# A change to a kernel

A Trainium2 kernel in Tile for eight cores. Each change is traced through the code before it is run; then its result is given, and at the end why.

## The inputs

From the reference program:

~~~python
D_MODEL = 1024
BATCH = 1
SEQ = 256
DEPTH = 1
HEAD_DIM = 128
H_DELTA = D_MODEL // HEAD_DIM
DK_DELTA = HEAD_DIM
DV_DELTA = HEAD_DIM
CONV_WIDTH = 4
CHUNK = 64
H_DIFF = D_MODEL // HEAD_DIM
DH_DIFF = HEAD_DIM // 2
DV_DIFF = HEAD_DIM
Q_BLOCK = 128
N_BUCKETS = 32
MAX_DISTANCE = 128
N_EXPERTS = 32
TOP_K = 4
D_FF = D_MODEL
SWIGLU_LIMIT = 7.0
SWIGLU_ALPHA = 1.702
EXPERT_BLOCK = 256
EPS = 1e-6
W_DELTA_QK = H_DELTA * DK_DELTA
W_DELTA_V = H_DELTA * DV_DELTA
W_DIFF_QK = H_DIFF * 2 * DH_DIFF
W_DIFF_V = H_DIFF * DV_DIFF
CONV_CH = 2 * W_DELTA_QK + W_DELTA_V
IN_SPLITS = (W_DELTA_QK, W_DELTA_QK, W_DELTA_V, W_DELTA_V, H_DELTA, H_DELTA,
             W_DIFF_QK, W_DIFF_QK, W_DIFF_V, D_MODEL, D_MODEL)
D_IN = sum(IN_SPLITS)
kernel_name = 'hybrid_gdn_diffattn_moe_block'
_drawn_inputs = setup_float32
def setup_float32(seed: int = 0) -> dict:
    key = jax.random.key(0)
    ks = jax.random.split(key, 24)
    def nrm(k, shape, scale):
        return scale * jax.random.normal(k, shape, jnp.float32)
    dt = jnp.exp(jax.random.uniform(ks[5], (DEPTH, H_DELTA), jnp.float32, math.log(1e-3), math.log(1e-1)))
    return {
        'x': nrm(ks[0], (BATCH, SEQ, D_MODEL), 1.0),
        'g_mix': 1.0 + nrm(ks[1], (DEPTH, D_MODEL), 0.02),
        'w_in': nrm(ks[2], (DEPTH, D_MODEL, D_IN), D_MODEL ** -0.5),
        'b_gate': nrm(ks[3], (DEPTH, 2, D_MODEL), 0.1),
        'conv_w': nrm(ks[4], (DEPTH, CONV_WIDTH, CONV_CH), CONV_WIDTH ** -0.5),
        'a_log': jnp.log(jax.random.uniform(ks[6], (DEPTH, H_DELTA), jnp.float32, 1.0, 16.0)),
        'dt_bias': dt + jnp.log(-jnp.expm1(-dt)),
        'g_delta_out': 1.0 + nrm(ks[7], (DEPTH, DV_DELTA), 0.02),
        'q_norm': 1.0 + nrm(ks[8], (DEPTH, DH_DIFF), 0.02),
        'k_norm': 1.0 + nrm(ks[9], (DEPTH, DH_DIFF), 0.02),
        'lambda_q1': nrm(ks[10], (DEPTH, DH_DIFF), 0.1),
        'lambda_k1': nrm(ks[11], (DEPTH, DH_DIFF), 0.1),
        'lambda_q2': nrm(ks[12], (DEPTH, DH_DIFF), 0.1),
        'lambda_k2': nrm(ks[13], (DEPTH, DH_DIFF), 0.1),
        'g_subln': 1.0 + nrm(ks[14], (DEPTH, DV_DIFF), 0.02),
        'rel_bias': nrm(ks[15], (N_BUCKETS, H_DIFF), 0.5),
        'w_o': nrm(ks[16], (DEPTH, D_MODEL, D_MODEL), D_MODEL ** -0.5),
        'g_ffn': 1.0 + nrm(ks[17], (DEPTH, D_MODEL), 0.02),
        'w_router': nrm(ks[18], (DEPTH, D_MODEL, N_EXPERTS), D_MODEL ** -0.5),
        'b_router': nrm(ks[19], (DEPTH, N_EXPERTS), 0.01),
        'w_up': nrm(ks[20], (DEPTH, N_EXPERTS, D_MODEL, 2 * D_FF), D_MODEL ** -0.5),
        'b_up': nrm(ks[21], (DEPTH, N_EXPERTS, 2 * D_FF), 0.02),
        'w_down': nrm(ks[22], (DEPTH, N_EXPERTS, D_FF, D_MODEL), D_FF ** -0.5),
        'b_down': nrm(ks[23], (DEPTH, N_EXPERTS, D_MODEL), 0.02),
    }
def setup_float32(seed=0):
    import zlib
    import numpy as np
    out = dict(_drawn_inputs(seed))
    spreads = {}
    factors = {'lambda_q1': 5.385, 'b_up': 5.65, 'b_down': 6.483, 'g_delta_out': 3.145}
    for name, (base, spread) in spreads.items():
        noise = np.random.default_rng([zlib.crc32(name.encode()), seed]).standard_normal(out[name].shape)
        drawn = base * np.exp(spread * noise) if base else spread * noise
        out[name] = __import__('jax').numpy.asarray(drawn.astype(out[name].dtype))
    for name, factor in factors.items():
        out[name] = (out[name] * factor).astype(out[name].dtype)
    return out
def setup_inputs():
    return {k: jnp.asarray(v).astype(jnp.bfloat16) for k, v in setup_float32(0).items()}
~~~

## The kernel

This version passes the check below. Parts that the changes do not touch are left out, as marked.

~~~python
from contextlib import ExitStack
import numpy as np
import ml_dtypes
import concourse.bass as bass
from concourse import mybir
BF = mybir.dt.bfloat16
HF = mybir.dt.float16
F32 = mybir.dt.float32
A = mybir.AluOpType
ACT = mybir.ActivationFunctionType
AX = mybir.AxisListType
ET = mybir.EngineType
EPS = 1e-6
ALL = [list(range(8))]
SEQ = ["m", "d", "m", "m", "b", "f", "d", "m", "b", "f", "d", "m", "f", "d", "m", "m", "r", "f", "f", "f",
 "mqfl", "mqfl", "mqvfl", "mvqfl", "mvqfgl", "mvqfg", "mvqfg", "mvqfg", "mvqfg", "mvqfgg", "mfgg", "mfgg", "mfgg", "mfgg", "fgg",
 "mf", "mf", "f", "m"]
CAP = 64
GATE = 23
NWARM = 12
def input_shard_spec():
    a = ("core_a", "core_b", "hbm")
    return {
        "w_up": (None, a, None, None),
        "w_down": (None, a, None, None),
        "b_up": (None, a, None),
        "b_down": (None, a, None),
        "w_o": (None, a, None),
        "a_log": (None, a),
        "dt_bias": (None, a),
        "rel_bias": (None, a),
    }
def _pack(cols):
    off, o = {}, 0
    for k, v in cols.items():
        off[k] = (o, o + v.shape[1])
        o += v.shape[1]
    return np.concatenate([np.asarray(v, np.float32) for v in cols.values()], 1).astype(np.float16), off
def _consts():
    i = np.arange(128)
    j, q = i[:, None], i[None, :]
    keep, mixc = {}, {}
    keep["ones"] = np.ones((128, 128))
    keep["su"] = (j < q).astype(np.float32)
    keep["sel16"] = (j % 16 == np.arange(16)[None, :]).astype(np.float32)
    for t in range(2):
        keep[f"selr{t}"] = (t * 16 + j % 16 == np.arange(32)[None, :]).astype(np.float32)
    keep["iota"] = np.broadcast_to(np.arange(1, CAP + 1)[None, :], (128, CAP))
    mixc["J"] = np.eye(128)[::-1]
    for n, s in enumerate([1, 2, 4, 8]):
        mixc[f"m{n}"] = -((j // (2 * s) == q // (2 * s)) & (j % (2 * s) < s) & (q % (2 * s) >= s)).astype(np.float32)
    mixc["tri"] = (j <= q).astype(np.float32)
    n = np.arange(256)
    nf = np.maximum(n, 1).astype(np.float32)
    large = 16 + (np.log(nf / np.float32(16)) / np.float32(np.log(8.0)) * np.float32(16)).astype(np.int32)
    bucket = np.where(n < 16, n, np.minimum(large, 31))
    oh = np.zeros((32, 384), np.float32)
    for m in range(256):
        oh[bucket[255 - m], m] = 1
    s4 = np.zeros((4, 4, CAP), np.float32)
    for k in range(4):
        s4[k, k, :] = 1
    bf = ml_dtypes.bfloat16
    return _pack(keep), _pack(mixc), oh.astype(bf), s4.reshape(4, 4 * CAP).astype(bf), np.eye(128).astype(np.float16)
def kernel(tc, ins, outs):
    nc = tc.nc
    V, S, T, G, SP = nc.vector, nc.scalar, nc.tensor, nc.gpsimd, nc.sync
    out = outs[0]
    (ck, koff), (cm, moff), coh, cs4, cid = _consts()
    h_k = nc.inline_tensor(ck, name="cst_k")
    h_m = nc.inline_tensor(cm, name="cst_m")
    h_oh = nc.inline_tensor(coh, name="cst_oh")
    h_s4 = nc.inline_tensor(cs4, name="cst_s4")
    h_id = nc.inline_tensor(cid, name="cst_id")
    def dep(a, b):
        tc.add_manual_dep(
            a.ins, b.ins.name,
            mybir.DependencyInfo(mybir.DependencyClass.Sync, mybir.DependencyReason.DATA), reason="order")
    with ExitStack() as st:
        cp = st.enter_context(tc.sbuf_pool(name="cp", bufs=1))
        wp = st.enter_context(tc.sbuf_pool(name="wp", bufs=28))
        cur = [cp]
        ps = st.enter_context(tc.psum_pool(name="ps", bufs=1))
        def sb(shape, dt, name, tag=None, bufs=None):
            return cur[0].tile(shape, dt, name=name, tag=tag or name, bufs=bufs)
        def x4(shape, dt, name):
            return cp.tile(shape, dt, name=name, tag="x4", bufs=2)
        def big(shape, dt, name):
            return wp.tile(shape, dt, name=name, tag="w")
        def bank(shape, dt, name, tag="b", bufs=8):
            return ps.tile(shape, dt, name=name, tag=tag, bufs=bufs)
        CK = sb([128, ck.shape[1]], HF, "CK")
        ident = sb([128, 128], HF, "ident")
        identb = sb([128, 128], BF, "identb")
        xo = sb([32, 1024], BF, "xo")
        bup = sb([128, 2048], BF, "bup")
        bdn = sb([4, 1024], BF, "bdn")
        s4 = sb([128, 4, CAP], BF, "s4")
        rowT = sb([128, 40], F32, "rowT")
        hgf = sb([128, 8, 128], F32, "hgf")
        hgb = hgf[:].rearrange("p a f -> p (a f)").bitcast(BF).rearrange("p (q t f) -> p q t f", q=4, t=2)
        hgw = sb([128, 2, 32], F32, "hgw")
        x2r = sb([128, 256], F32, "x2r")
        hrowf = sb([128, 128], F32, "hrowf")
        hrow = hrowf[:].bitcast(BF)
        wrow = sb([32, 32], F32, "wrow")
        wrg = sb([128, 8, 32], F32, "wrg")
        wr = sb([128, 8, 32], BF, "wr")
        epsT = sb([128, 1], F32, "epsT")
        gfk = sb([128, 8], BF, "gfk")
        ones = sb([128, 128], HF, "ones")
        br = sb([32, 32], BF, "br")
        mst = ExitStack()
        cur[0] = mst.enter_context(tc.sbuf_pool(name="mx", bufs=1))
        def ckc(n):
            a, b = koff[n]
            return CK[:, a:b]
        nm_ = cm.shape[1]
        CM = sb([128, nm_ + 5 * 128], HF, "CM")
        for n, o in (("tri1", 0), ("bd", 1), ("m4", 2), ("m5", 3), ("m6", 4)):
            moff[n] = (nm_ + o * 128, nm_ + o * 128 + 128)
        def cc(n):
            a, b = moff[n]
            return CM[:, a:b]
        def build_masks():
            G.memset(cc("tri1"), 1.0)
            G.memset(CM[:, nm_ + 128:], 0.0)
            for n, w, v in (("bd", 64, 1.0), ("m6", 64, -1.0), ("m5", 32, -1.0), ("m4", 16, -1.0)):
                for p in range(0, 128, 64 if n == "bd" else 2 * w):
                    c = moff[n][0] + p + (0 if n == "bd" else w)
                    G.memset(CM[p:p + w, c:c + w], v)
        triw = CM[:, moff["tri"][0]:moff["tri"][0] + 256]
        x_sb = x4([128, 2, 1024], BF, "x_sb")
        rows = sb([8, 128], BF, "rows")
        for t in range(2):
            SP.dma_start(out=x_sb[:, t, :], in_=ins["x"][0, t * 128:(t + 1) * 128, :])
        S.dma_start(out=ident[:], in_=h_id[:])
        S.dma_start(out=rows[0:8, :], in_=ins["g_mix"].rearrange("o (k c) -> (o k) c", k=8))
        pid = nc.partition_id()
        rowsB = sb([14, 128], BF, "rowsB")
        wib = [big([128, 2, 8, 128], BF, f"wi{i}") for i in range(5)]
        wi = [wib[i // 2][:, i % 2] for i in range(9)]
        offs = [1024, 0, 2048, 5136, 4112, 6160, 3072, 7184, 8208]
        w3 = ins["w_in"][0].rearrange("(k p) c -> p k c", p=128)
        wba = sb([128, 8, 16], BF, "wba")
        cw = ins["conv_w"][0]
        chain = []
        def load_wi(i):
            d = SP.dma_start(out=wi[i], in_=w3[:, :, bass.ds(pid * 128 + offs[i], 128)])
            if len(chain) >= 3:
                dep(d, chain[-3])
            chain.append(d)
        rowsC = sb([12, 128], BF, "rowsC")
        adt = sb([128, 2], BF, "adt")
        lmb = sb([1, 4, 64], BF, "lmb")
        rb = sb([32, 1], BF, "rb")
        oh = sb([32, 384], BF, "oh")
        wo = sb([128, 1024], BF, "wo")
        S.preload_act_table_set("natural_log_exp_and_others")
        load_wi(0)
        for g in (1, 0, 2):
            G.dma_start(out=rowsC[4 * g:4 + 4 * g, :], in_=cw[:, bass.ds(pid * 128 + g * 1024, 128)])
        SP.dma_start(out=wba[:], in_=w3[:, :, 4096:4112])
        G.dma_start(out=adt[:, 0:1], in_=ins["a_log"][:, :].partition_broadcast(128)[:, 0, :])
        G.dma_start(out=adt[:, 1:2], in_=ins["dt_bias"][:, :].partition_broadcast(128)[:, 0, :])
        SP.dma_start(out=CM[:, 0:nm_], in_=h_m[:])
        build_masks()
        G.dma_start(out=rb[:], in_=ins["rel_bias"][:, :])
        load_wi(3)
        G.dma_start(out=oh[:], in_=h_oh[:])
# ... lines 171 to 203 left out
        def wpiece(shape, name, i):
            if i < 28 or i >= 36:
                return wp.tile(shape, BF, name=name, tag="w")
            return sh["wp2"].tile(shape, BF, name=name, tag="w2")
# ... lines 208 to 231 left out
        def bulk_all(e):
            for _ in bulk(e):
                pass
# ... lines 235 to 240 left out
        qkg = sb([128, 2], F32, "qkg")
        gs8 = sb([128, 1], F32, "gs8")
        hT = x4([128, 8, 256], HF, "hT")
        ss = sb([128, 2], F32, "ss")
# ... lines 245 to 249 left out
        G1 = sb([128, 256], F32, "G1")
        G2 = sb([128, 256], F32, "G2")
        def f1(name, bufs=5):
            return sb([128, 256], F32, name, tag="f1", bufs=bufs)
        def sig_steps(o, z):
            S.activation(o, z, ACT.Exp, scale=-1.0)
            yield
            S.activation(o, o, ACT.Ln, bias=1.0)
            S.activation(o, o, ACT.Exp, scale=-1.0)
            yield
        def sig(o, z):
            for _ in sig_steps(o, z):
                pass
        def rsq(dst, src, scale):
            S.activation(dst, src, ACT.Ln, bias=epsT[:, 0:1], scale=scale)
            S.activation(dst, dst, ACT.Exp, scale=-0.5)
        def proj(dst, i):
            for k in range(8):
                T.matmul(dst, lhsT=wi[i][:, k, :], rhs=hT[:, k, :], start=(k == 0), stop=(k == 7))
                if k == 3:
                    yield
        def conv(g):
            pc = bank([128, 256], F32, f"pc{g}")
            for j in range(4):
                T.matmul(pc[:], lhsT=dg[:, g * 4 + j, :], rhs=xpad[:, g, j:j + 256], start=(j == 0), stop=(j == 3))
            return pc
        def ev(c, dst, src):
            if c == 0:
                V.tensor_copy(dst, src)
            else:
                S.copy(dst, src)
        def main():
# ... lines 282 to 294 left out
            for t in range(2):
                S.activation(jk[:], x_sb[:, t, :], ACT.Square, accum_out=ss[:, t:t + 1])
            rsq(rs[:], ss[:], 1.0 / 1024)
            for k in range(2):
# ... lines 299 to 325 left out
            V.tensor_scalar(zk[:], pc[:], -40.0, None, A.max)
            th = f1("thk")
            sig(th[:], zk[:])
            yield
            sk = f1("sk")
            V.tensor_tensor(sk[:], th[:], zk[:], A.mult)
            sq = sb([128, 256], BF, "sqk")
            S.activation(sq[:], sk[:], ACT.Square)
            pn = bank([128, 256], F32, "pnk")
            T.matmul(pn[:], lhsT=ones[:], rhs=sq[:], start=True, stop=True)
            yield
            rn = f1("rnk")
            rsq(rn[:], pn[:], 1.0)
            yield
            kn = sb([128, 256], HF, "kn")
            V.tensor_tensor(kn[:], sk[:], rn[:], A.mult)
            sh["kn"] = kn
            pkk = bank([128, 3, 128], F32, "pkk")
            T.matmul(pkk[:, 0:2, :], lhsT=kn[:, 0:128], rhs=kn[:], start=True, stop=True)
            T.matmul(pkk[:, 2, :], lhsT=kn[:, 128:256], rhs=kn[:, 128:256], start=True, stop=True)
            yield
            E = sh["E"]
            AT = sb([128, 3, 128], HF, "AT")
            V.tensor_tensor(AT[:], pkk[:], E[:], A.mult)
            sh["AT"] = AT
            ATm = sb([128, 7, 2, 128], HF, "ATm")
            for n in range(3):
                V.tensor_tensor(ATm[:, n], AT[:, 0:3:2, :], cc(f"m{n}").unsqueeze(1).to_broadcast([128, 2, 128]), A.mult)
            for n in range(3, 7):
                G.tensor_tensor(ATm[:, n], AT[:, 0:3:2, :], cc(f"m{n}").unsqueeze(1).to_broadcast([128, 2, 128]), A.mult)
            TTc, Tc = [None, None], [None, None]
            for c in range(2):
                pP = bank([128, 128], F32, f"pP0{c}")
                T.matmul(pP[:], lhsT=ident[:], rhs=ident[:], start=True, stop=False)
                T.matmul(pP[:], lhsT=ATm[:, 0, c, :], rhs=ident[:], start=False, stop=True)
                TTc[c] = sb([128, 128], HF, f"TT0{c}", tag=f"TT{c}", bufs=2)
                V.tensor_tensor(TTc[c][:], ident[:], ATm[:, 0, c, :], A.add)
                Tc[c] = sb([128, 128], HF, f"T0{c}", tag=f"T{c}", bufs=2)
                ev(c, Tc[c][:], pP[:])
            yield
            for n in range(1, 7):
                IP = [None, None]
                for c in range(2):
                    pP = bank([128, 128], F32, f"pP{n}{c}")
                    T.matmul(pP[:], lhsT=ident[:], rhs=ident[:], start=True, stop=False)
                    T.matmul(pP[:], lhsT=ATm[:, n, c, :], rhs=Tc[c][:], start=False, stop=True)
                    IP[c] = sb([128, 128], HF, f"IP{n}{c}", tag=f"IP{c}", bufs=2)
                    ev(c, IP[c][:], pP[:])
                yield
                for c in range(2):
                    p2 = bank([128, 2, 128], F32, f"pT{n}{c}")
                    if n < 6:
                        T.matmul(p2[:, 0, :], lhsT=TTc[c][:], rhs=IP[c][:], start=True, stop=True)
                        Tc[c] = sb([128, 128], HF, f"T{n}{c}", tag=f"T{c}", bufs=2)
                    T.matmul(p2[:, 1, :], lhsT=IP[c][:], rhs=TTc[c][:], start=True, stop=True)
                    TTc[c] = sb([128, 128], HF, f"TT{n}{c}", tag=f"TT{c}", bufs=2)
                    if n < 6:
                        ev(c, Tc[c][:], p2[:, 0, :])
                    ev(c, TTc[c][:], p2[:, 1, :])
                yield
            v2, nA, QKT = sh["v2"], sh["nA"], sh["QKT"]
            ww = sb([128, 2, 128], HF, "ww")
            BT = sb([128, 128], HF, "BT")
            pw1 = bank([128, 2, 128], F32, "pw1")
            T.matmul(pw1[:, 0, :], lhsT=TTc[0][:], rhs=v2[:, 0, :], start=True, stop=True)
            T.matmul(pw1[:, 1, :], lhsT=nA[:], rhs=TTc[1][:], start=True, stop=True)
            S.copy(BT[:], pw1[:, 1, :])
            V.tensor_copy(ww[:, 0, :], pw1[:, 0, :])
            pw2 = bank([128, 128], F32, "pw2")
            T.matmul(pw2[:], lhsT=TTc[1][:], rhs=v2[:, 1, :], start=True, stop=False)
            yield
            T.matmul(pw2[:], lhsT=BT[:], rhs=ww[:, 0, :], start=False, stop=True)
            V.tensor_copy(ww[:, 1, :], pw2[:])
            po = bank([128, 256], F32, "po")
            T.matmul(po[:], lhsT=ww[:, 0, :], rhs=QKT[:, 0:2, :], start=True, stop=False)
            yield
            T.matmul(po[:, 128:256], lhsT=ww[:, 1, :], rhs=QKT[:, 2, :], start=False, stop=True)
            so = sb([128, 256], BF, "so")
            S.activation(so[:], po[:], ACT.Square)
            og1 = f1("og1")
            V.tensor_tensor(og1[:], po[:], G1[:], A.mult)
            pno = bank([128, 256], F32, "pno")
            T.matmul(pno[:], lhsT=ones[:], rhs=so[:], start=True, stop=True)
            yield
            rno = f1("rno")
            rsq(rno[:], pno[:], 1.0 / 128)
            yield
            V.tensor_tensor(og1[:], og1[:], rno[:], A.mult)
            mixT = sb([128, 256], HF, "mixT")
            V.tensor_tensor(mixT[:], og1[:], sh["od"][:], A.add)
            part = x4([128, 2, 1024], HF, "part")
            for t in range(2):
                for h in range(2):
                    px = bank([128, 512], F32, f"px{t}{h}")
                    T.matmul(px[:], lhsT=mixT[:, t * 128:(t + 1) * 128], rhs=wo[:, h * 512:(h + 1) * 512], start=True, stop=True)
                    ev(h, part[:, t, h * 512:(h + 1) * 512], px[:])
            sh["part"] = part
        def decay():
            pba = bank([128, 2, 16], F32, "pba")
            for t in range(2):
                for k in range(8):
                    T.matmul(pba[:, t, :], lhsT=hT[:, k, t * 128:(t + 1) * 128], rhs=wba[:, k, :], start=(k == 0), stop=(k == 7))
            adf = sb([128, 2], F32, "adf")
            V.tensor_copy(adf[:], adt[:])
            ba = sb([128, 2, 2], F32, "ba")
            for t in range(2):
                V.tensor_scalar(ba[:, t, :].unsqueeze(2), pba[:, t].rearrange("p (b h) -> p b h", b=2)[:, :, bass.ds(pid, 1)], rs[:, t:t + 1], None, A.mult)
            beta = sb([128, 2], F32, "beta")
            av = sb([128, 2], F32, "av")
            nu = sb([128, 4], F32, "nu")
            gg = sb([128, 2], F32, "gg")
            ea = sb([128, 1], F32, "ea")
            S.activation(ea[:], adf[:, 0:1], ACT.Exp)
            V.tensor_scalar(av[:], ba[:, :, 1], adf[:, 1:2], None, A.add)
            V.tensor_scalar(nu[:, 2:4], ba[:, :, 0], -1.0, 40.0, A.mult, A.min)
            V.scalar_tensor_tensor(nu[:, 0:2], av[:], -1.0, av[:], A.mult, A.min)
            S.activation(nu[:], nu[:], ACT.Exp)
            S.activation(nu[:], nu[:], ACT.Ln, bias=1.0)
            S.activation(beta[:], nu[:, 2:4], ACT.Exp, scale=-1.0)
            yield
            V.scalar_tensor_tensor(gg[:], av[:], 0.0, nu[:, 0:2], A.max, A.add)
            V.tensor_scalar(gg[:], gg[:], ea[:, 0:1], -1.0, A.mult, A.mult)
            gh = sb([128, 2, 2], HF, "gh")
            V.tensor_copy(gh[:, 0, :], gg[:])
            V.tensor_tensor(gh[:, 1, :], gg[:], gh[:, 0, :], A.subtract)
            pg = bank([128, 260], F32, "pg")
            for i in range(2):
                T.matmul(pg[:, 0:256], lhsT=gh[:, i, 0:1].to_broadcast([128, 128]), rhs=triw[:], start=(i == 0), stop=False)
                T.matmul(pg[:, 128:256], lhsT=gh[:, i, 1:2].to_broadcast([128, 128]), rhs=triw[:, 0:128], start=False, stop=False)
            for i in range(2):
                T.matmul(pg[:, 256:257], lhsT=triw[:, 0:128], rhs=gh[:, i, 0:1], start=False, stop=False)
                T.matmul(pg[:, 257:258], lhsT=ones[:], rhs=gh[:, i, 0:1], start=False, stop=False)
                T.matmul(pg[:, 257:258], lhsT=triw[:, 0:128], rhs=gh[:, i, 1:2], start=False, stop=(i == 1))
            yield
            gcc = sb([128, 2], F32, "gcc")
            V.tensor_copy(gcc[:], pg[:, 256:258])
            E = sb([128, 3, 128], F32, "E")
            sh["E"] = E
            V.tensor_scalar(E[:, 0:2, :].rearrange("p a b -> p (a b)"), pg[:, 0:256], gcc[:, 0:1], 0.0, A.subtract, A.min)
            V.tensor_scalar(E[:, 2, :], pg[:, 128:256], gcc[:, 1:2], 0.0, A.subtract, A.min)
            S.activation(E[:], E[:], ACT.Exp)
            yield
            V.scalar_tensor_tensor(E[:, 0, :], E[:, 0, :], beta[:, 0:1], triw[:, 0:128], A.mult, A.mult)
            V.tensor_scalar(E[:, 1, :], E[:, 1, :], beta[:, 0:1], None, A.mult)
            V.scalar_tensor_tensor(E[:, 2, :], E[:, 2, :], beta[:, 1:2], triw[:, 0:128], A.mult, A.mult)
            yield
        def qch():
            pjq = bank([128, 256], F32, "pjq")
            yield from proj(pjq[:], 1)
            yield
            V.tensor_tensor(xpad[:, 0, 3:259], pjq[:], rsb[:], A.mult)
            pc = conv(0)
            yield
            z = f1("zq")
            V.tensor_scalar(z[:], pc[:], -40.0, None, A.max)
            th = f1("thq")
            yield from sig_steps(th[:], z[:])
            V.tensor_tensor(th[:], th[:], z[:], A.mult)
            sq = sb([128, 256], BF, "sqq")
            S.activation(sq[:], th[:], ACT.Square)
            yield
            pn = bank([128, 256], F32, "pnq")
            T.matmul(pn[:], lhsT=ones[:], rhs=sq[:], start=True, stop=True)
            rn = f1("rnq")
            rsq(rn[:], pn[:], 1.0)
            yield
            qn = sb([128, 256], HF, "qn")
            V.tensor_tensor(qn[:], th[:], rn[:], A.mult)
            yield
            pkq = bank([128, 3, 128], F32, "pkq")
            kn = sh["kn"]
            T.matmul(pkq[:, 0:2, :], lhsT=kn[:, 0:128], rhs=qn[:], start=True, stop=True)
            T.matmul(pkq[:, 2, :], lhsT=kn[:, 128:256], rhs=qn[:, 128:256], start=True, stop=True)
            yield
            QKT = sb([128, 3, 128], HF, "QKT")
            V.scalar_tensor_tensor(QKT[:], pkq[:], 128 ** -0.5, sh["E"][:], A.mult, A.mult)
            sh["QKT"] = QKT
        def vch():
            pj = bank([128, 256], F32, "pjv")
            yield from proj(pj[:], 2)
            yield
            V.tensor_tensor(xpad[:, 2, 3:259], pj[:], rsb[:], A.mult)
            pc = conv(2)
            yield
            z = f1("zv")
            V.tensor_scalar(z[:], pc[:], -40.0, None, A.max)
            th = f1("thv")
            yield from sig_steps(th[:], z[:])
            sv = sb([128, 256], HF, "sv")
            V.tensor_tensor(sv[:], th[:], z[:], A.mult)
            yield
            v2 = sb([128, 2, 128], HF, "v2")
            nA = sb([128, 128], HF, "nA")
            pv = bank([128, 3, 128], HF, "pv")
            for t in range(2):
                T.transpose(out=pv[:, t, :], in_=sv[:, t * 128:(t + 1) * 128], identity=ident[:])
            T.transpose(out=pv[:, 2, :], in_=sh["AT"][:, 1, :], identity=ident[:])
            yield
            V.tensor_copy(v2[:], pv[:, 0:2, :])
            S.activation(nA[:], pv[:, 2, :], ACT.Copy, scale=-1.0)
            sh["v2"], sh["nA"] = v2, nA
        def rowprep():
            prB = bank([128, 14], BF, "prB")
            T.transpose(out=prB[:], in_=rowsB[:], identity=identb[0:14, 0:14])
            V.tensor_copy(rowT[:, 20:34], prB[:])
            V.tensor_scalar(qkg[:, 0:1], rowT[:, 28:29], 0.125, None, A.mult)
            V.tensor_copy(qkg[:, 1:2], rowT[:, 29:30])
            V.tensor_scalar(gs8[:], rowT[:, 33:34], 0.8, None, A.mult)
            yield
        def bias():
            pf = bank([1, 384], F32, "pf")
            T.matmul(pf[:], lhsT=rb[:], rhs=oh[:], start=True, stop=True)
            yield
            fb = sb([1, 384], HF, "fb")
            V.tensor_copy(fb[:], pf[:])
            V.memset(fb[:, 256:384], -60000.0)
            Hk = sb([128, 256], HF, "Hk")
            src = fb[0:1, 0:256]
            src = bass.AP(src.tensor, src.offset, [list(src.ap[0]), [1, 128], [1, 256]])
            G.dma_start(out=Hk[:], in_=src)
            sh["Hk"] = Hk
        def lamb():
            lp = sb([1, 2, 64], F32, "lp")
            ld = sb([1, 2], F32, "ld")
            nl1 = sb([1, 1], F32, "nl1")
            nlam = sb([128, 1], F32, "nlam")
            sh["nlam"] = nlam
            V.tensor_tensor(lp[:], lmb[:, 0:2, :], lmb[:, 2:4, :], A.mult)
            V.tensor_reduce(ld[:], lp[:], AX.X, A.add)
            yield
            S.activation(ld[:], ld[:], ACT.Exp)
            yield
            V.tensor_scalar(nl1[:], ld[:, 0:1], ld[:, 1:2], 0.2, A.subtract, A.add)
            yield
            pl = bank([128, 2], F32, "pl")
            T.matmul(pl[:, 0:1], lhsT=onesf[0:1, :], rhs=nl1[:], start=True, stop=True)
            yield
            V.tensor_copy(nlam[:], pl[:, 0:1])
        def diff():
            qkd = sb([128, 2, 256], HF, "qkd")
            qks = sb([128, 2, 256], F32, "qks", tag="f2", bufs=3)
            sqd = sb([128, 2, 256], BF, "sqd")
            rnd = sb([128, 2, 256], F32, "rnd", tag="f2", bufs=3)
            for i, slot in ((1, 3), (0, 4)):
                pd = bank([128, 256], F32, f"pd{i}")
                yield from proj(pd[:], slot)
                yield
                V.tensor_tensor(qks[:, i, :], pd[:], rsb[:], A.mult)
                S.activation(sqd[:, i, :], qks[:, i, :], ACT.Square)
                yield
                pnd = bank([128, 256], F32, f"pnd{i}")
                T.matmul(pnd[:], lhsT=cc("bd"), rhs=sqd[:, i, :], start=True, stop=True)
                rsq(rnd[:, i, :], pnd[:], 1.0 / 64)
                yield
                V.scalar_tensor_tensor(qkd[:, i, :], qks[:, i, :], qkg[:, i:i + 1], rnd[:, i, :], A.mult, A.mult)
            Hk = sh["Hk"]
            mx = sb([128, 2, 2], F32, "mx")
            zs = sb([128, 2, 2], F32, "zs")
            P1 = sb([128, 2, 384], F32, "P1")
            vd = sb([128, 2, 128], HF, "vd")
            for m in range(2):
                pS = bank([128, 384], F32, f"pS{m}")
                T.matmul(pS[:, 0:128], lhsT=cc("J"), rhs=Hk[:, 128:256], start=True, stop=False)
                T.matmul(pS[:, 128:384], lhsT=cc("J"), rhs=Hk[:], start=False, stop=False)
                ms = slice(m * 64, m * 64 + 64)
                T.matmul(pS[:, 0:128], lhsT=qkd[ms, 0, 0:128], rhs=qkd[ms, 1, 0:128], start=False, stop=False)
                T.matmul(pS[:, 128:384], lhsT=qkd[ms, 0, 128:256], rhs=qkd[ms, 1, :], start=False, stop=True)
                yield
                for t, sl in enumerate([slice(0, 128), slice(128, 384)]):
                    V.tensor_reduce(mx[:, m, t:t + 1], pS[:, sl], AX.X, A.max, negate=True)
                yield
                for t, sl in enumerate([slice(0, 128), slice(128, 384)]):
                    S.activation(P1[:, m, sl], pS[:, sl], ACT.Exp, bias=mx[:, m, t:t + 1], accum_out=zs[:, m, t:t + 1])
            pvd = bank([128, 2, 128], F32, "pvd")
            for t in range(2):
                for k in range(8):
                    T.matmul(pvd[:, t, :], lhsT=hT[:, k, t * 128:(t + 1) * 128], rhs=wi[5][:, k, :], start=(k == 0), stop=(k == 7))
                yield
            for t in range(2):
                V.tensor_scalar(vd[:, t, :], pvd[:, t, :], rs[:, t:t + 1], None, A.mult)
            V.reciprocal(zs[:], zs[:])
            V.tensor_scalar(zs[:, 1, :], zs[:, 1, :], sh["nlam"][:, 0:1], -1.0, A.mult, A.mult)
            yield
            at = sb([128, 384], HF, "at")
            for t, sl in enumerate([slice(0, 128), slice(128, 384)]):
                G.tensor_scalar(P1[:, 1, sl], P1[:, 1, sl], zs[:, 1, t:t + 1], None, A.mult)
            yield
            for t, sl in enumerate([slice(0, 128), slice(128, 384)]):
                V.scalar_tensor_tensor(at[:, sl], P1[:, 0, sl], zs[:, 0, t:t + 1], P1[:, 1, sl], A.mult, A.add)
            yield
            pat = bank([128, 3, 128], HF, "pat")
            for i in range(3):
                T.transpose(out=pat[:, i, :], in_=at[:, i * 128:(i + 1) * 128], identity=ident[:])
            yield
            atT = sb([128, 3, 128], HF, "atT")
            S.copy(atT[:], pat[:])
            yield
            pod = bank([128, 256], F32, "pod")
            T.matmul(pod[:], lhsT=vd[:, 0, :], rhs=atT[:, 0:2, :], start=True, stop=False)
            T.matmul(pod[:, 128:256], lhsT=vd[:, 1, :], rhs=atT[:, 2, :], start=False, stop=True)
            sod = sb([128, 256], BF, "sod")
            S.activation(sod[:], pod[:], ACT.Square)
            od = sb([128, 256], F32, "od")
            V.tensor_tensor(od[:], pod[:], G2[:], A.mult)
            yield
            pnod = bank([128, 256], F32, "pnod")
            T.matmul(pnod[:], lhsT=ones[:], rhs=sod[:], start=True, stop=True)
            rod = f1("rod")
            rsq(rod[:], pnod[:], 1.0 / 128)
            yield
            V.tensor_tensor(od[:], od[:], rod[:], A.mult)
            sh["od"] = od
        def gates():
            sg = sb([128, 3, 256], F32, "sg")
            za = sb([128, 256], F32, "za")
            for q in (2, 0, 1):
                pz = bank([128, 256], F32, f"pz{q}")
                yield from proj(pz[:], 6 + q)
                yield
                if q == 0:
                    V.tensor_tensor(za[:], pz[:], rsb[:], A.mult)
                    V.tensor_scalar(sg[:, 0, :], za[:], -40.0, None, A.max)
                else:
                    V.tensor_tensor(sg[:, q, :], pz[:], rsb[:], A.mult)
                    V.tensor_scalar(sg[:, q, :], sg[:, q, :], rowT[:, 29 + q:30 + q], -40.0, A.add, A.max)
                yield
                if q == 2:
                    yield from sig_steps(sg[:, q, :], sg[:, q, :])
                    V.tensor_scalar(G2[:], sg[:, 2, :], gs8[:, 0:1], None, A.mult)
            S.activation(sg[:, 0:2, :], sg[:, 0:2, :], ACT.Exp, scale=-1.0)
            yield
            S.activation(sg[:, 0:2, :], sg[:, 0:2, :], ACT.Ln, bias=1.0)
            yield
            V.tensor_tensor(sg[:, 1, :], sg[:, 0, :], sg[:, 1, :], A.add)
            S.activation(sg[:, 1, :], sg[:, 1, :], ACT.Exp, scale=-1.0)
            yield
            V.scalar_tensor_tensor(G1[:], za[:], rowT[:, 32:33], sg[:, 1, :], A.mult, A.mult)
        def warm():
            while True:
                pw = bank([128, 512], F32, "pw")
                T.matmul(pw[:], lhsT=ident[:], rhs=CM[:, 0:512], start=True, stop=True)
                yield
        with tc.manual_schedule(engines={ET.PE, ET.DVE, ET.Activation}):
            m = main()
            wm = warm()
            ch = {"d": decay(), "q": qch(), "v": vch(), "r": rowprep(), "b": bias(), "f": diff(), "g": gates(), "l": lamb()}
            def run(seq):
                for c in seq:
                    if c == "m":
                        next(m, None)
                    elif c == "w":
                        next(wm)
                    else:
                        next(ch[c], "end")
            for seq in SEQ:
                run(seq)
            for g in [*ch.values(), m]:
                for _ in g:
                    pass
        part = sh["part"]
        mst.close()
        cur[0] = st.enter_context(tc.sbuf_pool(name="moe", bufs=1, reuse_waits="tile"))
        sh["wp2"] = st.enter_context(tc.sbuf_pool(name="wp2", bufs=8, reuse_waits="tile"))
        G.tensor_tensor(wrg[:], wr[:], gfk[:].unsqueeze(2).to_broadcast([128, 8, 32]), A.mult)
        recv = x4([128, 2, 1024], HF, "recv")
        with tc.collective(replica_groups=ALL, shared_outs=[recv[:]], sems=1) as c:
            inc = c.remote_dma_broadcast_einops(recv[:], part[:], remote_sem=c.sems[0],
                                                rearrange="R (S p) t f -> S (R p) t f", sizes={"p": 16})
            c.wait_inc(c.sems[0], inc, acquire=[recv[:]])
        with tc.manual_schedule(engines={ET.PE, ET.DVE, ET.Activation}):
            pxt = bank([128, 8, 2, 16], F32, "pxt")
            pxr = bank([128, 256], F32, "pxr")
            for k in range(8):
                T.matmul(pxt[:, k], lhsT=xo[:, k::8], rhs=ident[0:32, 0:32], start=(k == 0), stop=False)
            for q in range(4):
                T.matmul(pxr[q * 32:q * 32 + 32, :], lhsT=ident[0:32, 0:32], rhs=xo[:, q * 256:(q + 1) * 256], start=True, stop=False)
            for k in range(8):
                for t in range(2):
                    T.matmul(pxt[:, k, t, :], lhsT=recv[:, t, k::8], rhs=ckc("sel16"), start=False, stop=(k == 7 and t == 1))
            x2T = sb([128, 8, 32], F32, "x2T")
            pxv = pxt[:].rearrange("p k t q -> p k (t q)")
            V.tensor_copy(x2T[:], pxv)
            sqx = sb([128, 8, 32], BF, "sqx")
            S.activation(sqx[:], pxv, ACT.Square)
            for t in range(2):
                for q in range(4):
                    T.matmul(pxr[q * 32:q * 32 + 32, :], lhsT=ckc(f"selr{t}"), rhs=recv[:, t, q * 256:(q + 1) * 256], start=False, stop=(t == 1))
            pss = bank([128, 2], F32, "pss")
            plg = bank([32, 64], F32, "plg")
            def logits(ks):
                for k in ks:
                    T.matmul(plg[:, 0:32], lhsT=x2T[:, k, :], rhs=wrg[:, k, :], start=(k == 0), stop=(k == 7))
            for k in range(8):
                for q in range(4):
                    T.matmul(pss[q * 32:q * 32 + 32, 0:1], lhsT=sqx[:, k, :], rhs=ones[:, 0:1], start=(k == 0), stop=(k == 7))
            logits(range(8))
            for i in range(NWARM):
                pw = bank([128, 512], F32, f"warm{i}") if i == 0 else pw
                T.matmul(pw[:], lhsT=identb[:], rhs=bup[:, 0:512], start=True, stop=True)
            rr = sb([128, 1], F32, "rr")
            S.activation(rr[:], pss[:, 0:1], ACT.Ln, bias=epsT[:, 0:1], scale=1.0 / 1024)
            S.activation(rr[:], rr[:], ACT.Exp, scale=-0.5)
            S.activation(hrow[:, 0:256], pxr[:], ACT.Copy, scale=rr[:, 0:1])
            lg = sb([32, 32], F32, "lg")
            V.scalar_tensor_tensor(lg[:], plg[:, 0:32], rr[0:32, 0:1], br[:], A.mult, A.add)
            mx8 = sb([32, 8], F32, "mx8")
            V.max(mx8[:], lg[:])
            nm = sb([32, 1], F32, "nm")
            V.tensor_scalar(nm[:], mx8[:, 0:1], -1.0, None, A.mult)
            V.memset(mx8[:, 4:8], 3e38)
            lr = sb([32, 32], F32, "lr")
            V.match_replace(lr[:], mx8[:], lg[:], -3e38)
            ex = sb([32, 32], F32, "ex")
            S.activation(ex[:], lg[:], ACT.Exp, bias=nm[:, 0:1])
            tdum = sb([1, 1], F32, "tdum")
            S.activation(tdum[:], nm[0:1, 0:1], ACT.Tanh)
            esum = sb([32, 1], F32, "esum")
            V.scalar_tensor_tensor(ex[:], lr[:], -2.9e38, ex[:], A.is_lt, A.mult, accum_out=esum[:])
            V.reciprocal(esum[:], esum[:])
            wlast = V.tensor_scalar(wrow[:], ex[:], esum[:, 0:1], None, A.mult)
            V.tensor_copy(x2r[:], pxr[:])
        n0 = len(chain)
        for _ in b2:
            pass
        bulk_all(2)
        with tc.collective(replica_groups=ALL, shared_outs=[hgf[:], hgw[:]], sems=2) as c:
            inc = c.remote_dma_broadcast_einops(hgf[:], hrowf[:], remote_sem=c.sems[0],
                                                repeat="R (a p) f -> S (R p) a f", sizes={"p": 16})
            incw = c.remote_dma_broadcast_einops(hgw[:], wrow[:], remote_sem=c.sems[1],
                                                 repeat="R (t p) f -> S (R p) t f", sizes={"p": 16})
            c.wait_inc(c.sems[0], inc, acquire=[hgf[:]])
            c.wait_inc(c.sems[1], incw, acquire=[hgw[:]])
        wl = sb([128, 2, 4], F32, "wl")
        mk = sb([128, 2, 4], BF, "mk")
        ppos = bank([128, 3, 4], F32, "ppos")
        posm = sb([128, 2, 4], F32, "posm")
        Pm = sb([128, 2, 4, CAP], BF, "Pm")
        Pw = sb([128, 2, 4, 2, CAP], BF, "Pw")
        xsT = sb([128, 8, 4, CAP], BF, "xsT")
        cnt = sb([1, 5], mybir.dt.int32, "cnt")
        part2 = x4([128, 2, 2, 512], BF, "part2")
        PwT = sb([128, 4, 256], BF, "PwT")
        def combine_weights():
            for t in range(2):
                for e in range(4):
                    V.tensor_scalar(Pw[:, t, e], ckc("iota").unsqueeze(1).to_broadcast([128, 2, CAP]), posm[:, t, e:e + 1],
                                    wl[:, t, e:e + 1], A.is_equal, A.mult)
            pPw = bank([128, 4, 256], BF, "pPw")
            for e in range(4):
                for t in range(2):
                    T.transpose(out=pPw[:, e, t * 128:(t + 1) * 128], in_=Pw[:, t, e, :, :].rearrange("p a b -> p (a b)"), identity=identb[:])
            S.copy(PwT[:], pPw[:])
            wlb = sb([128, 2, 4], BF, "wlb")
            V.tensor_copy(wlb[:], wl[:])
            pwl = bank([4, 256], BF, "pwl")
            for t in range(2):
                T.transpose(out=pwl[:, t * 128:(t + 1) * 128], in_=wlb[:, t, :], identity=identb[:])
            wlT = sb([4, 256], BF, "wlT")
            V.tensor_copy(wlT[:], pwl[:])
            return wlT
        def bias_down(wlT):
            for t in range(2):
                for b in range(2):
                    acc[t][b] = bank([128, 512], F32, f"acc{t}{b}")
                    T.matmul(acc[t][b][:], lhsT=wlT[:, t * 128:(t + 1) * 128], rhs=bdn[:, b * 512:(b + 1) * 512], start=True, stop=False)
        def overflow(e, j, wuo, wdo, bks):
            n = f"{e}{j}"
            po = sb([128, 2], F32, "po" + n, tag="o_po")
            V.tensor_scalar(po[:], posm[:, :, e], -float(CAP * j), None, A.add)
            pm = sb([128, 2, 2, CAP], BF, "pm" + n, tag="o_pm")
            for t in range(2):
                V.tensor_scalar(pm[:, 0, t], ckc("iota"), po[:, t:t + 1], None, A.is_equal)
                V.tensor_scalar(pm[:, 1, t], ckc("iota"), po[:, t:t + 1], wl[:, t, e:e + 1], A.is_equal, A.mult)
            px = bks[0][:].rearrange("p (k c) -> p k c", k=8)
# ... lines 800 to 840 left out
        def all_overflow():
            engs = (ET.PE, ET.DVE, ET.Activation, ET.SP)
            cntv = nc.values_load(cnt[0:1, 4:5], engines=engs, min_val=0, max_val=256)
            with tc.If(cntv > CAP, preferred_fallthrough_block=False):
                bks = [bank([128, 512], F32, f"obk{i}") for i in range(3)]
                wuo = [wp.tile([128, 4, 512], BF, name=f"wuo{i}", tag="w") for i in range(8)]
                wdo = [wp.tile([128, 2, 1024], BF, name=f"wdo{i}", tag="w") for i in range(4)]
# ... lines 848 to 875 left out
        def up_el(e, pr):
            pu = pus[e, pr]
            gm = sb([128, 256], F32, f"gm{e}{pr}", tag="gm", bufs=2)
            lc = sb([128, 256], F32, f"lc{e}{pr}", tag="lc", bufs=2)
            tg = sb([128, 256], F32, f"tg{e}{pr}", tag="tg", bufs=2)
            ac = sb([128, 256], BF, f"ac{e}{pr}", tag="ac", bufs=2)
            V.tensor_scalar(gm[:], pu[:, 0::2], 7.0, None, A.min)
            S.activation(tg[:], gm[:], ACT.Tanh, scale=0.851)
            V.tensor_scalar(lc[:], pu[:, 1::2], -7.0, 7.0, A.max, A.min)
            V.scalar_tensor_tensor(lc[:], lc[:], 1.0, gm[:], A.add, A.mult)
            V.scalar_tensor_tensor(ac[:], tg[:], 1.0, lc[:], A.add, A.mult)
            acs[e, pr] = ac
        def tr(e, pr):
            pat = bank([128, 2, 128], F32, f"paT{e}{pr}")
            for j in range(2):
                for h in range(2):
                    c = j * 128 + h * 64
                    T.matmul(pat[h * 64:h * 64 + 64, j, :], lhsT=acs[e, pr][:, c:c + 64], rhs=identb[:], start=True, stop=True)
            S.copy(actT[e][:, pr * 2:pr * 2 + 2, :], pat[:])
# ... lines 895 to 908 left out
        def comb(e):
            for t in range(2):
                for b in range(2):
                    T.matmul(acc[t][b][:], lhsT=PwT[b * 64:b * 64 + 64, e, t * 128:(t + 1) * 128], rhs=yes[e][b * 64:b * 64 + 64, :],
                             start=False, stop=(e == 3))
# ... lines 914 to 994 left out
~~~

## The check

Each version is built for the chip and then run in the instruction-level simulator with its race detector on. The run must end, and the outputs must be finite and agree with the reference within bounds. A version can fail by a data race, a semaphore race, a deadlock, NaN or inf, wrong values, a read of memory that it has not written, or a refusal by the build. The simulator fills memory that was never written with NaN and refuses most reads of bytes that still belong to an earlier tile. Tile gives a tile its slot at its first write; tiles of one tag take their slots in the order in which the code first writes them, while other ready work may be reordered; a deadlock over slots is found when the kernel is built.

## Change 1, to the kernel above

~~~diff
--- before.py
+++ after.py
@@ -13,7 +13,7 @@
 EPS = 1e-6
 ALL = [list(range(8))]
 SEQ = ["m", "d", "m", "m", "b", "f", "d", "m", "b", "f", "d", "m", "f", "d", "m", "m", "r", "f", "f", "f",
- "mqfl", "mqfl", "mqvfl", "mvqfl", "mvqfgl", "mvqfg", "mvqfg", "mvqfg", "mvqfg", "mvqfgg", "mfgg", "mfgg", "mfgg", "mfgg", "fgg",
+ "mqfl", "mqfl", "mqvfgl", "mvqfgl", "mvqfgl", "mvqfg", "mvqfg", "mvqfgg", "mvqfgg", "mvqfgg", "mvqfgg", "mvqfg", "mf", "mf", "f",
  "mf", "mf", "f", "m"]
 CAP = 64
 GATE = 23
@@ -474,15 +474,17 @@
             yield from proj(pjq[:], 1)
             yield
             V.tensor_tensor(xpad[:, 0, 3:259], pjq[:], rsb[:], A.mult)
+            yield
             pc = conv(0)
             yield
             z = f1("zq")
             V.tensor_scalar(z[:], pc[:], -40.0, None, A.max)
             th = f1("thq")
             yield from sig_steps(th[:], z[:])
-            V.tensor_tensor(th[:], th[:], z[:], A.mult)
+            G.tensor_tensor(th[:], th[:], z[:], A.mult)
             sq = sb([128, 256], BF, "sqq")
-            S.activation(sq[:], th[:], ACT.Square)
+            G.tensor_tensor(sq[:], th[:], th[:], A.mult)
+            yield
             yield
             pn = bank([128, 256], F32, "pnq")
             T.matmul(pn[:], lhsT=ones[:], rhs=sq[:], start=True, stop=True)
@@ -505,6 +507,7 @@
             yield from proj(pj[:], 2)
             yield
             V.tensor_tensor(xpad[:, 2, 3:259], pj[:], rsb[:], A.mult)
+            yield
             pc = conv(2)
             yield
             z = f1("zv")
@@ -512,7 +515,8 @@
             th = f1("thv")
             yield from sig_steps(th[:], z[:])
             sv = sb([128, 256], HF, "sv")
-            V.tensor_tensor(sv[:], th[:], z[:], A.mult)
+            G.tensor_tensor(sv[:], th[:], z[:], A.mult)
+            yield
             yield
             v2 = sb([128, 2, 128], HF, "v2")
             nA = sb([128, 128], HF, "nA")
@@ -651,7 +655,7 @@
                 yield
                 if q == 2:
                     yield from sig_steps(sg[:, q, :], sg[:, q, :])
-                    V.tensor_scalar(G2[:], sg[:, 2, :], gs8[:, 0:1], None, A.mult)
+                    G.tensor_scalar(G2[:], sg[:, 2, :], gs8[:, 0:1], None, A.mult)
             S.activation(sg[:, 0:2, :], sg[:, 0:2, :], ACT.Exp, scale=-1.0)
             yield
             S.activation(sg[:, 0:2, :], sg[:, 0:2, :], ACT.Ln, bias=1.0)
~~~

### Trace

1. Hunks in order.
 - `SEQ`: new interleaving of the generators m, q, v, f, g, l.
 - `qch`: a yield between the `xpad[:, 0, ...]` write and `conv(0)`; the `th*z` product and the square into `sqq` move to G, with one more yield after them.
 - `vch`: a yield before `conv(2)`; `sv` is written by G, with one more yield.
 - `gates`: `G2` is written by `G.tensor_scalar`.
 - Tags touched: `f1` (5 slots), PSUM tag `b` (8 banks). No shape or size changes.

2. Are the G operands legal? `th`, `z`, `sq`, `sv`, `sg`, `G2` and `gs8` all come from `sb(...)`, so they are SBUF. The Trainium skill's GPSIMD reference bars only PSUM. `pc` is read by `V.tensor_scalar(z[:], pc[:], ...)`, which stays on V. The mixed F32 to BF/HF outputs are elementwise writes like the ATm products that G already makes. Space is unchanged.

3. Does the in-place `G.tensor_tensor(th, th, z)` followed by `G.tensor_tensor(sq, th, th)` race? The GPSIMD page warns that consecutive Pool instructions do not order different cores. Here each core reads only its own 16 partitions, and the tile dependence on `th` also gives the second product a wait. The later `T.matmul(pn[:], lhsT=ones[:], rhs=sq[:])` and `T.transpose(... sv ...)` are dependents on tiles written by G, so they receive waits.

4. Counts of calls per generator. The twenty single entries give m 7, d 4, b 2, f 6, r 1, and are unchanged. Number the following strings as rounds. New rounds 1-2 `mqfl`, 3 `mqvfgl`, 4-5 `mvqfgl`, 6-7 `mvqfg`, 8-11 `mvqfgg`, 12 `mvqfg`, 13-14 `mf`, 15 `f`, 16-17 `mf`, 18 `f`, 19 `m`. Totals over the rounds: m 17, q 12, v 10, f 18, g 14, l 5. The old totals were m 17, q 10, v 8, f 18, g 17, l 5.

5. q by hand. Calls 1-2 do the projection, 3 writes `xpad`, 4 does the conv, 5 and 6 cover z and the sigmoid, 7 holds the rest of the sigmoid and the G products, and the added yield makes 8 empty. Counting yields: 1 proj, 2, 3 xpad, 4 conv, 5 and 6 sigmoid, 7 after the products, 8 empty, 9 `pn`/`rn`, 10 `qn`, call 11 `pkq` reading `sh["kn"]`, call 12 `QKT`. With q in every round 1-12, `QKT` exists at round 12.

6. v by hand. It starts in round 3. Call 3 writes `xpad`, 4 conv, 5 z, 7 `sv`, 8 empty, 9 `pv` reading `sh["AT"]` (round 11), 10 writes `v2`, `nA` (round 12).

7. Main, with U yields before the printed `V.tensor_scalar(zk...)`. `kn` is in segment U+4, `AT` in U+5, the six loop trips in U+6 to U+17, `v2, nA, QKT = sh[...]` in U+18, `og1` reading `G1` in U+20, `sh["od"]` in U+22. After round 12 main has had 19 calls. `QKT` and `v2` come in time when U+18 exceeds 19, so U is at least 2. The old order has `G1` written in round 14 after m call 21, which already required U of at least 2. `kn` and `AT` were needed by m call 16 in the old order, and are now needed at calls 17 and 18, so they are looser.

8. f: calls 20 (round 14) read `G2`. In gates, three yields plus two of `sig_steps` put `G2` in g call 6, which falls in round 8. `nlam` is read in f call 15 (round 9) and `lamb` ends at l call 5 (round 5). `sh["od"]` is set at f call 22, round 16, after m call 22. Main takes it in segment U+22, at least 24. Both close.

9. Is `G1` written before it is read? Gates has 3×3 + 2 + 3 = 14 yields, so `G1` is written in call 15. The new `SEQ` has only 14 g calls, where the old one had 17. Call 15 therefore runs in `for g in [*ch.values(), m]`, where gates is drained before m. `SEQ` gives main 24 calls. The read in segment U+20 lies in the drain when U is at least 5, and inside `SEQ`, ahead of the write, when U is 4 or less. U depends on main's lines that are left out. They cover the build of `hT`, `rsb`, `dg`, the k projection and conv. If main has `yield from proj`, a yield after it, one after the conv and one before the first "d", they make about four. Any yield round the `rsb` or `dg` work makes five. The printed lines do not decide it.

10. f1 slots. `zq`, `thq` appear in round 5. `zv`, `thv` come in round 7, just before the G product frees `zq`, so four are live. `kn` was made by then for small U, so `sk`/`rnk` are gone. `rnq` in round 9 meets `thq` read by G and `zv`, `thv` already consumed by `sv`. At most five are live. `rod` comes in round 15, with q and v done.

11. Banks. Main evacuates `pP` and `pT` within their segments. q, v, f, g each hold about one bank across a yield, main one or two. Eight are not exceeded. `pc` from the moved `conv` is still read one call later.

12. Do the moved convs read complete data? `xpad[:, g, 3:259]` is written by V one call earlier and other chains write other g rows, so the added yields only widen the gap.

13. Weighing. New G work, slots, banks and the `QKT`/`v2`/`G2`/`od` order all close. The riskiest access is `G1[:]` in `og1`, now written only in the drain; the line that closes it is the drain with m last, provided main has at least five yields before `zk`. No printed line shows the opposite. If it fails, it does so by a read of the unwritten `G1`. The forecast is a narrow pass.

Verdict before the run: it passes the check (chance of passing: 57 in 100).

### Result

The version read memory that it had not written, or went out of bounds.

~~~text
concourse.bass_interp.WorkerFailure: Worker process crashed during simulation: 1 (exit code 1), 2 (exit code 1), 3 (exit code 1), 4 (exit code 1), 5 (exit code 1), 6 (exit code 1), 7 (exit code 1), 8 (exit code 1)
Worker 1 raised RuntimeError: Attempt to read data for sbuf tensor G1_264 (id: 76) accessed memory that's uninitialized
(The other workers' errors are in this exception's `raised`, and on stderr.)
~~~

## Trying a fix

Step 9 found this fault. `G1_264` in the message is the `G1` tile that `og1` reads, so its branch U at most 4 holds. `SEQ` must supply the fifteenth g call before that read; one more g beside round 13's m and f does so.

~~~diff
--- before.py
+++ after.py
@@ -14,5 +14,5 @@
 ALL = [list(range(8))]
 SEQ = ["m", "d", "m", "m", "b", "f", "d", "m", "b", "f", "d", "m", "f", "d", "m", "m", "r", "f", "f", "f",
- "mqfl", "mqfl", "mqvfgl", "mvqfgl", "mvqfgl", "mvqfg", "mvqfg", "mvqfgg", "mvqfgg", "mvqfgg", "mvqfgg", "mvqfg", "mf", "mf", "f",
+ "mqfl", "mqfl", "mqvfgl", "mvqfgl", "mvqfgl", "mvqfg", "mvqfg", "mvqfgg", "mvqfgg", "mvqfgg", "mvqfgg", "mvqfg", "mfg", "mf", "f",
  "mf", "mf", "f", "m"]
 CAP = 64
~~~

Call 15 of `gates` now writes `G1` in round 13, after main's call 20. The old order wrote it after call 21 and passed, so every U that it allowed still works. The moved segment is one V instruction and takes no `f1` slot or PSUM bank. `od` comes at f call 22, before main's segment U+22. A later fault hidden by the crash is the remaining, small risk. Chance of passing: 91 in 100.

The patched version passed the check.

The run confirms the order: the fifteenth g call now comes before main's read, and no further fault was hidden behind the crash. It does not fix U, and the patched version was not run on a chip. The patch cures the fault and gives up no part of the change, only the later place of `G1`'s write. The G hunks passed together; no run tested one alone.

## Why change 1 failed

The rule comes from the code: generator order is program order, and a read with no earlier write has nothing to wait for. Before the change, the 17 "g" of `SEQ` reached the fifteenth call after main's 21st, ahead of the read. Change 1 issues only 14, so the write fell to the drain, after the read.

On a chip. It would be harmed too (not run): nothing orders the read after the write, so stale SBUF bytes would enter `og1`, then `mixT` and the sent `part`.

The trace in hindsight. Step 9 left the shortage open: "Any yield round the `rsb` or `dg` work makes five." Step 13 turned that into a pass on the condition of "at least five yields before `zk`".

The printed order leans to four at most, though nothing printed rules out a yield round the `rsb` or `dg` work. `SEQ` opens "m", "d", and the first `decay()` segment reads `hT` and `rs`, so main has likely built both by its first yield. The step's own list then gives about four yields, and with four the read is main's 24th call, inside `SEQ`. The fifth was supposed without a line for it. Step 13 also called the drain "the line that closes it", although the drain is what runs too late.

The totals for q, v, f and l hold on recount, with two slips that change no conclusion. Step 5 puts the rest of the sigmoid in q call 7, but `sig_steps` finishes in call 6. Step 7 puts one need at m call 17, but q call 11 and v call 9 both fall in round 11, after m call 18, so `kn` and `AT` are both needed by call 18. Step 2's comparison is loose as well: the `ATm` products read and write only HF, and it is the patched run that shows the mixed F32 to BF/HF writes accepted.

The runs confine the yields before `zk` to 2 to 4: `QKT` needs at least 2, and the failed `G1` read allows at most 4. The patched version writes `G1` after m call 20, which is in time for each of these.

To carry over. When a change re-deals the calls of hand-scheduled generators, count the yields before each write that another generator reads and compare with the calls issued before that read; a write left to the final drain is safe only if its reader is shown to come after it.
